# A change to a kernel

A Trainium2 kernel in raw Bass. Each change is traced through the code before it is run; then its result is given, and at the end why.

## The inputs

From the reference program:

~~~python
D_MODEL = 1024
BATCH = 1
SEQ = 256
DEPTH = 1
D_MIX = 1024
HG_HEADS = 4
HG_KDIM = 128
HG_VDIM = 128
HG_WIDTH = HG_HEADS * HG_VDIM
HG_CHUNK = 64
SW_HEADS = 4
SW_HDIM = 64
SW_WIDTH = SW_HEADS * SW_HDIM
SW_PATTERNS = ((128, 1), (512, 4), (2048, 16))
SW_BLOCK = 128
RK_HEADS = 4
RK_HDIM = 64
RK_WIDTH = RK_HEADS * RK_HDIM
RK_DECAY_LORA = 64
RK_AAA_LORA = 64
RK_MV_LORA = 32
RK_GATE_LORA = 128
RK_GN_EPS = 64e-5
HG_IN = 4 * HG_WIDTH
SW_IN = 3 * SW_WIDTH
RK_IN = 3 * RK_WIDTH + RK_DECAY_LORA + RK_AAA_LORA + RK_GATE_LORA
N_IN = HG_IN + SW_IN + RK_IN
D_FF = 2816
CONV_W = 3
PLE_DIM = 256
NORM_EPS = 1e-6
MEM_LEN = 256
EPS = 1e-6
NEG_INF = -1e30
CONV_WIDTH = 512
CONV_KERNEL = 31
NSA_HEADS = 8
HEAD_DIM = 64
NSA_WIDTH = NSA_HEADS * HEAD_DIM
NSA_KV_GROUPS = 2
HEADS_PER_GROUP = NSA_HEADS // NSA_KV_GROUPS
KV_WIDTH = NSA_KV_GROUPS * HEAD_DIM
MIX_WIDTH = CONV_WIDTH + NSA_WIDTH
ROT_DIM = HEAD_DIM // 4
ROPE_THETA = 500000.0
CMP_BLOCK = 32
CMP_STRIDE = 16
def setup_inputs(seed=0):
    out = dict(first_inputs(seed))
    for name, value in second_inputs(seed + 1).items():
        if name != "x":
            out[name + "_2"] = value
    return out
def setup_inputs(seed=0):
    import zlib
    import numpy as np
    out = dict(_drawn_inputs(seed))
    spreads = {}
    factors = {'norm_mix_g': 3.71,
     'norm_ffn_g': 4.109,
     'norm_ple_g': 8.0,
     'final_norm_g': 2.787,
     'hgrn_gnorm_g': 7.196,
     'rwkv_w2': 8.0,
     'rwkv_a0': 4.623,
     'rwkv_a2': 5.119,
     'rwkv_k_k': 6.656,
     'rwkv_k_a': 4.307,
     'rwkv_ln_w': 8.0,
     'rwkv_ln_b': 8.0,
     'ffn_conv_b': 4.439,
     'mix_norm_g_2': 5.917,
     'conv_dw_b_2': 3.35,
     'conv_ln_g_2': 6.249,
     'conv_ln_b_2': 7.512,
     'cmp_pos_2': 8.0,
     'cmp_b1_2': 8.0,
     'cmp_b2_2': 8.0,
     'mem_q_norm_g_2': 8.0,
     'mem_kv_norm_g_2': 8.0,
     'peer_norm_g_2': 8.0,
     'peer_w_q_2': 4.173,
     'peer_sub_keys_2': 4.145,
     'peer_u_2': 4.582,
     'peer_v_2': 4.157,
     'final_norm_g_2': 2.823}
    for name, (base, spread) in spreads.items():
        noise = np.random.default_rng([zlib.crc32(name.encode()), seed]).standard_normal(out[name].shape)
        drawn = base * np.exp(spread * noise) if base else spread * noise
        out[name] = jnp.asarray(drawn.astype(out[name].dtype))
    for name, factor in factors.items():
        out[name] = (out[name] * factor).astype(out[name].dtype)
    return out
~~~

## The kernel

This version passes the check below. Parts that the changes do not touch are left out, as marked.

~~~python
import concourse.bass as bass
import numpy as np
from concourse import mybir
from contextlib import ExitStack
F32 = mybir.dt.float32
F32R = mybir.dt.float32r
BF16 = mybir.dt.bfloat16
I32 = mybir.dt.int32
U32 = mybir.dt.uint32
ALU = mybir.AluOpType
ACT = mybir.ActivationFunctionType
AX = mybir.AxisListType
P = 128
T = 256
TT = T // P
D = 1024
KD = D // P
CW = 512
UNIT = 1024
UNITS = 4
# ... lines 21 to 30 left out
CONV_K, CONV_T = 31, 4
# ... lines 32 to 42 left out
EARLY_SELECT, EARLY_GATES = 36, 32
EARLY = EARLY_SELECT + EARLY_GATES
# ... lines 45 to 63 left out
for _name, _count in (("w_in feature", 5), ("w_in token", 3), ("mem_k", 2), ("mem_v", 2), ("w_out", 2), ("ffn_up", 11), ("ple_proj, ffn_down", 6),
                      ("ple_gate", 2), ("w_in_2 token", 3), ("w_in_2 feature", 2), ("w_out_2", 2), ("mem_q", 2), ("mem_o", 2), ("peer_q", 4), ("peer early u", EARLY // 4),
                      ("peer early v", EARLY // 4), ("peer", (P - EARLY) // 2 + 1)):
# ... lines 67 to 86 left out
    first = []
# ... lines 88 to 113 left out
class Lane:
    def __init__(self, sem, chained):
        self.sem, self.chained, self.n, self.steps, self.known = sem, chained, 0, [], {}
        self.strand, self.last = "main", {"main": 0}
    def now(self):
        return (self.sem, self.last[self.strand])
    def wait(self, *needs):
        for need in needs:
# ... lines 122 to 124 left out
            if self.known.get(id(sem), 0) < value:
                self.known[id(sem)] = value
                self.steps.append(lambda e, sem=sem, value=value: e.wait_ge(sem, value))
    def do(self, f, *needs, own=None):
# ... lines 129 to 132 left out
        self.last[self.strand] = self.n
        self.steps.append(lambda e: f(e).then_inc(self.sem, 1))
        return self.now()
    def quiet(self, f, *needs):
        self.wait(*needs)
        self.steps.append(f)
    def emit(self, e):
        for step in self.steps:
# ... lines 141 to 147 left out
    def take(self, n=1):
        lo, count = self.range[self.strand]
        turn = self.turn[self.strand]
        if n == 2 and turn % 2:
            turn += 1
        at = lo + turn % count
        assert not self.closed & set(range(at, at + n))
        self.turn[self.strand] = turn + n
        needs = [x for b in range(at, at + n) for x in self.free[b]]
        return at, self.pairs[at // 2][:, at % 2 * 512:(at % 2 + n) * 512], needs
    def release(self, at, n, *tokens):
        for b in range(at, at + n):
            self.free[b] = tokens
def build(nc, stream, cols, rows, consts0, consts1, consts2, x, mem, positions, small_w, cmp_w1, cmp_w2, peer_keys, p_t, out):
    ctx = ExitStack()
    with ctx:
        def sb(name, shape, dt=F32):
            return ctx.enter_context(nc.sbuf_tensor(name, shape, dt))
        def sem(name):
            return ctx.enter_context(nc.semaphore(name))
# ... lines 168 to 174 stand in the diff
        col = sb("col", [P, N_COLS])
        row = sb("row", [P, D])
        ident_iota = sb("ident_iota", [P, 2 * P])
        picks = sb("picks", [P, 3, T])
        ss = sb("ss", [P, 40])
        ident, iota = ident_iota[:, 0:P], ident_iota[:, P:2 * P]
        ps_chunk = [ctx.enter_context(nc.psum_tensor(f"ps_chunk{i}", [P, 1024], F32)) for i in range(2)]
        ps_misc = ctx.enter_context(nc.psum_tensor("ps_misc", [P, 4, 512], F32))
        misc = ps_misc[:, :, :].rearrange("p b n -> p (b n)")
        banks = Banks([ps_chunk[0][:, :], ps_chunk[1][:, :], misc[:, 0:1024], misc[:, 1024:2048]])
        s_w = [sem(f"s_w{i}") for i in range(UNITS)]
        s_hi1, s_hi = sem("s_hi1"), sem("s_hi")
        s_lo1, s_lo = sem("s_lo1"), sem("s_lo")
        s_use1, s_use = sem("s_use1"), sem("s_use")
        s_ev = sem("s_ev")
        s_out = sem("s_out")
        pe = Lane(sem("s_pe"), False)
        dve = Lane(sem("s_dve"), True)
        act = Lane(sem("s_act"), True)
        pool = Lane(sem("s_pool"), True)
# ... lines 195 to 198 left out
        def r(plan, name):
            at, n = plan[name]
            return row[:, at:at + n]
# ... lines 202 to 222 left out
        def fence():
            totals = [lane.now() for lane in work] + [(s_use, UNITS * chunk_at[0]), (s_ev, chunk_at[0])]
# ... lines 225 to 227 left out
        def mm(out, lhsT, rhs, start=True, stop=True):
            return lambda e: e.matmul(out, lhsT, rhs, start=start, stop=stop, skip_group_check=True)
# ... lines 230 to 273 left out
        through = []
# ... lines 275 to 289 left out
        def feed(e):
            def put(q, u):
                src = stream[u, :, :] if isinstance(u, int) else stream[bass.ds(u, 1), :, :].rearrange("a p n -> p (a n)")
                e.dma_start(raw[q][:, :], src).then_inc(s_w[q], 16)
            for q in range(UNITS):
                put(q, q)
            with e.Fori(1, chunk_at[0]) as i:
                for q in range(UNITS):
                    e.wait_ge(s_lo1, i * UNITS + (q + 1 - UNITS))
                    e.wait_ge(s_lo, i * UNITS + (q + 1 - UNITS))
                    put(q, i * UNITS + q)
        sp.steps.append(feed)
        def over_chunks(lane, first, count, body):
            def run(e):
                n, end = first, first + count
                while n < end and (n == first or n % 2):
                    body(e, n % 2, n, n // 2)
                    n += 1
                pairs = (end - n) // 2
                if pairs > 1:
                    with e.Fori(0, pairs) as i:
                        for slot in range(2):
                            body(e, slot, i * 2 + (n + slot), i + n // 2)
                    n += 2 * pairs
                while n < end:
                    body(e, n % 2, n, n // 2)
                    n += 1
            lane.steps.append(run)
        widths = {STREAM["w_in token"][0] + 2: RK_H * RK_N, STREAM["w_in_2 token"][0] + 1: 280}
        def split_hi(e, q, n, width=CW):
            e.wait_ge(s_w[q], n * 16 + 16)
            for part, used_up, made in ((0, s_use1, s_hi1), (1, s_use, s_hi)):
                if not isinstance(n, int) or UNITS * n + q >= 2:
                    e.wait_ge(used_up, n * UNITS + (q - 1))
                s = slice(part * CW, part * CW + width)
                e.activation(w_hi[q % 2][:, s], raw[q][:, s], ACT.Copy).then_inc(made, 1)
        def split_lo(e, q, n, parts=(0, 1), width=CW):
            for part, high, made in [((0, s_hi1, s_lo1), (1, s_hi, s_lo))[i] for i in parts]:
                e.wait_ge(high, n * UNITS + (q + 1))
                s = slice(part * CW, part * CW + width)
                e.tensor_tensor(w_lo[q % 2][:, s], raw[q][:, s], w_hi[q % 2][:, s].bitcast(F32),
                                ALU.subtract).then_inc(made, 1)
        halves_of_unit = ((0, s_lo1, s_use1), (1, s_lo, s_use))
        split_ahead = [1]
        def split_chunks(first, count, act_hooks=(), dve_hooks=(), more=0, ahead=2, act_lead={}, dve_lead={}):
            begin = split_ahead[0]
            split_ahead[0] = ahead
            for lane, split, hooks, lead in ((act, split_hi, act_hooks, act_lead), (dve, split_lo, dve_hooks, dve_lead)):
# ... lines 338 to 355 left out
                def run(e, body=body, split=split, hooks=hooks):
                    body(e, first, 0, False, begin)
                    n, end = first + 1, first + count + min(more, 1)
                    pairs = (end - n) // 2
                    if pairs > 2:
                        for _ in range(2):
                            body(e, n, (n - 1) % 2, True)
                            n += 1
                        with e.Fori(0, pairs - 1) as i:
                            for s in range(2):
                                body(e, i * 2 + (n + s), (n + s - 1) % 2, True)
                        n += 2 * (pairs - 1)
                    while n < end:
                        body(e, n, (n - 1) % 2, True)
                        n += 1
                    if more:
                        with e.Fori(0, more - 1) as i:
                            body(e, i + n, 0, False)
                    else:
                        for hook in hooks:
                            if hook:
                                hook(e, (n - 1) % 2, n - 1)
                        for q in range(1, ahead):
                            split(e, q, n)
# ... lines 380 to 382 left out
        def product3(e, o, stationary, moving, start, stop, low_x=None):
            for i, (a, b) in enumerate(((0, 0), (1, 0), (0, 1)) if low_x is None else ((0, 0), (0, 1), (1, 0))):
                if i == 2 and low_x is not None:
                    e.wait_ge(*low_x)
                last = e.matmul(o, stationary[a], moving[b], start=start and i == 0, stop=stop and i == 2,
                                skip_group_check=True)
            return last
        def high_x(e, o, w, k, start):
            for i, a in enumerate(w):
                e.matmul(o, a[:, k * P:(k + 1) * P], x_hi[:, k, :], start=start and i == 0, stop=False,
                         skip_group_check=True)
        def low_x(e, o, w, tiles, made):
            for k in tiles:
                e.wait_ge(*made[k][1])
                last = e.matmul(o, w[0][:, k * P:(k + 1) * P], x_lo[:, k, :], start=False, stop=k == KD - 1,
                                skip_group_check=True)
# ... lines 399 to 403 left out
        def multiply(name, token_major, by_k=(), between=None):
# ... lines 405 to 407 left out
            def first_two(e, slot, n):
# ... lines 409 to 415 left out
                for o, w in units:
                    for part, _, used_up in halves_of_unit:
                        low_x(e, o, w, range(4 * part, 4 * part + 4), by_k).then_inc(used_up, 1)
            def last_unit(e, slot, n):
                q = UNITS - 1
                w = (w_hi[q % 2], w_lo[q % 2])
                for t in range(TT):
                    for part, made, used_up in halves_of_unit:
# ... lines 424 to 429 left out
                        if t == TT - 1:
                            last.then_inc(used_up, 1)
# ... lines 432 to 435 left out
            def body(e, slot, n, half):
                room(e, n)
                fresh = isinstance(n, int) and n == first and by_k
                for q in range(UNITS):
# ... lines 440 to 447 left out
                    for part, made, used_up in halves_of_unit:
# ... lines 449 to 463 left out
                        last.then_inc(used_up, 1)
# ... lines 465 to 477 left out
        def woven_products(u, n, q, part, some, token_major, ps, left, x_made=None, tile_end=False):
            width = widths.get(n, CW)
            w = (w_hi[u % 2], w_lo[u % 2])
            _, made, used_up = halves_of_unit[part]
            def run(e):
                e.wait_ge(made, u + 1)
                if token_major:
                    if q == 0 and part == 0 and n:
                        e.wait_ge(*left[some])
                    k = 2 * q + part
                    if x_made:
                        e.wait_ge(*x_made[k][0])
                    last = product3(e, ps[:, some * CW:some * CW + width],
                                    [x[:, k, some * P:(some + 1) * P] for x in (x_hi, x_lo)],
                                    [a[:, part * CW:part * CW + width] for a in w], k == 0, k == KD - 1,
                                    x_made[k][1] if x_made else None)
                else:
                    if q % 2 == 0 and part == 0 and some == 0 and n:
                        e.wait_ge(*left[q // 2])
                    for k in range(4 * part + 2 * some, 4 * part + 2 * some + 2):
                        last = product3(e, ps[:, q * T:(q + 1) * T],
                                        [a[:, k * P:(k + 1) * P] for a in w],
                                        [x[:, k, :] for x in (x_hi, x_lo)], k == 0, k == KD - 1)
                if some:
                    last.then_inc(used_up, 1)
                elif tile_end:
                    last.then_inc(s_tile, 1)
            pe.quiet(run)
        def woven_first_two(u, ps, left, by_k, i):
            units = [(ps[:, q * T:(q + 1) * T], (w_hi[q], w_lo[q])) for q in range(2)]
            def high(e):
# ... lines 509 to 516 left out
            def low(e):
# ... lines 518 to 521 left out
        def woven_first_halves(u, ps, left, by_k, i):
            units = [(ps[:, q * T:(q + 1) * T], (w_hi[q], w_lo[q])) for q in range(2)]
            def high(which, tiles):
                def run(e):
                    if which[0] == 0 and tiles[0] == 0 and u:
                        e.wait_ge(*left)
                    for k in tiles:
                        e.wait_ge(*by_k[k][0])
                        for q in which:
                            o, w = units[q]
                            if k % 4 == 0:
                                e.wait_ge(halves_of_unit[k // 4][1], u + q + 1)
                            high_x(e, o, w, k, k == 0 and q == 0)
                return run
            def low(q, part):
                def run(e):
                    o, w = units[q]
                    low_x(e, o, w, range(4 * part, 4 * part + 4), by_k).then_inc(halves_of_unit[part][2], 1)
# ... lines 540 to 542 left out
        def dense(first, count, token_major, evac, *needs, by_k=(), pairs=1, func=lambda n: ACT.Copy, midway=None,
# ... lines 544 to 550 left out
            def evacuate(u):
                n, q = divmod(u, UNITS)
                width = widths.get(n, CW)
                for b in ((0, 1) if token_major and q == UNITS - 1 else (q // 2,) if not token_major and q % 2 else ()):
                    s = slice(b * CW, b * CW + width)
                    left = (s_eva, s_ev)[b]
                    def run(e, s=s, left=left, **scaled):
                        e.wait_ge(s_use, u + 1)
                        e.activation(evac(n)[:, s], ps_chunk[n % pairs][:, s], func(n), **scaled).then_inc(left, 1)
                    def by_token(e, s=s, left=left):
                        e.wait_ge(s_use, u + 1)
                        e.tensor_tensor(evac(n)[:, s].rearrange("p (k t) -> p k t", t=T),
                                        ps_chunk[n % pairs][:, s].rearrange("p (k t) -> p k t", t=T),
                                        scale[0].unsqueeze(1).broadcast_to([P, CW // T, T]),
                                        ALU.mult).then_inc(s_scaled if func(n) != ACT.Copy else left, 1)
# ... lines 566 to 612 left out
        def dense_again(first, end):
            split_up_to[0], dense_end[0] = UNITS * first + split_ahead[0], UNITS * end + 1
            split_ahead[0] = 1
            pool.wait((s_lo1, split_up_to[0]))
# ... lines 617 to 628 left out
        def copy_hook(first, dst):
            def hook(e, slot, m):
                e.wait_ge(s_use, m * UNITS + UNITS)
                at = m - first
                e.activation(dst(at) if isinstance(at, int) else dst(bass.ds(at, 1)), ps_chunk[slot][:, :],
                             ACT.Copy).then_inc(s_ev, 1)
# ... lines 635 to 743 left out
        def into_x(src, k, gain, needs):
            pieces = [src[:, i * T:(i + 1) * T] for i in range(src.shape[1] // T)]
            high = [act.do(lambda e, i=i, piece=piece: e.activation(x_hi[:, k + i, :], piece, ACT.Copy, scale=gain(k + i)),
# ... lines 747 to 811 left out
        def add_projection(name, by_k=()):
# ... lines 813 to 816 left out
            def add(e, slot, m):
                if m == first:
                    e.wait_ge(s_use, m * UNITS + UNITS)
                    e.tensor_tensor(h[:, :, 0:CW], h[:, :, 0:CW],
                                    ps_chunk[slot][:, :].rearrange("p (t n) -> p t n", t=TT), ALU.add).then_inc(s_ev, 1)
# ... lines 822 to 824 left out
                for t in range(TT):
                    e.wait_ge(*((s_tile, tile), (s_use, m * UNITS + UNITS))[t])
# ... lines 827 to 829 left out
                e.sem_inc(s_ev, 1)
# ... lines 831 to 839 left out
        def woven_projection(name, order, x_parts, needs, gain=None, turn_at=(0, 0)):
# ... lines 841 to 846 left out
            def first_half(e):
                e.wait_ge(s_use, first * UNITS + end_0)
                e.tensor_tensor(h[:, :, 0:CW], h[:, :, 0:CW],
                                ps_chunk[first % 2][:, :].rearrange("p (t n) -> p t n", t=TT), ALU.add).then_inc(s_ev, 1)
# ... lines 851 to 855 left out
            def second_half(e):
# ... lines 857 to 859 left out
                for t in range(TT):
                    e.wait_ge(*((s_tile, tile), (s_use, first * UNITS + 2 * UNITS))[t])
# ... lines 862 to 866 left out
                e.sem_inc(s_ev, 1)
            for i, (chunk, q) in enumerate(order):
# ... lines 869 to 871 left out
                for part, some in ((0, 0), (1, 0), (0, 1), (1, 1)) if last else ((0, 0), (0, 1), (1, 0), (1, 1)):
                    if chunk == 0:
# ... lines 874 to 876 left out
                        pe.wait(*x_parts[q, some])
# ... lines 878 to 923 left out
        def split_second():
            if split_ahead[0] == 1:
                dve.wait((s_lo1, UNITS * chunk_at[0] + 1))
# ... lines 927 to 929 left out
        def second_unit():
            assert split_ahead[0] == 1
            n, split_ahead[0] = chunk_at[0], 2
            def second_low():
                dve.wait((s_lo1, UNITS * n + 1))
# ... lines 935 to 979 left out
        def second_high(e):
            e.wait_ge(s_w[1], 16)
            e.wait_ge(s_hi1, 1)
            e.wait_ge(s_hi, 1)
            for part, made in ((0, s_hi1), (1, s_hi)):
                s = slice(part * CW, (part + 1) * CW)
                e.tensor_copy(w_hi[1][:, s], raw[1][:, s]).then_inc(made, 1)
# ... lines 987 to 1150 left out
        def rwkv():
# ... lines 1152 to 1277 left out
            halves = [slice(0, 4), slice(4, 8)]
# ... lines 1279 to 1420 left out
        def dense_chunks():
            later = {8: lambda: load("k1", lora, small_w), 12: lambda: load("k1", k1, consts1),
# ... lines 1423 to 1465 left out
        dve.wait((s_lo1, dense_end[0]))
# ... lines 1467 to 1469 left out
        def ffn(added):
# ... lines 1471 to 1478 left out
            def newest_tap(e, slot, m):
                i = m - first
                e.wait_ge(s_use, m * UNITS + UNITS)
# ... lines 1482 to 1489 left out
            def older_taps(e, slot, m):
# ... lines 1491 to 1503 left out
                e.sem_inc(s_ev, 1)
# ... lines 1505 to 1510 left out
            def gated(e, slot, m):
                i = m - first
                e.wait_ge(s_silu, i + 1)
                if not isinstance(i, int) or i > 1:
                    e.wait_ge(s_gl, i - 1)
                gv = GV[:, slot, :].rearrange("p (a t) -> p a t", a=2)
                e.tensor_tensor(gv, UC[:, slot, 0:2, :], UC[:, slot, 2:4, :], ALU.mult).then_inc(s_gv, 1)
                e.wait_ge(s_gv, i + 1)
                e.tensor_copy(GT_hi[:, bass.ds(i * 2, 2), :], gv).then_inc(s_gt, 1)
            def low_parts(e):
                def one(i, slot):
                    e.wait_ge(s_gt, i + 1)
                    e.tensor_tensor(GT_lo[:, bass.ds(i * 2, 2), :], GV[:, slot, :].rearrange("p (a t) -> p a t", a=2),
                                    GT_hi[:, bass.ds(i * 2, 2), :].bitcast(F32), ALU.subtract).then_inc(s_gl, 1)
# ... lines 1525 to 1542 left out
        def ffn_down(GT_hi, GT_lo, s_gl, first, count, into_p):
            pe.wait(into_p, *[x for b in range(4, 8) for x in banks.free[b]])
            places["ple"] = cut(2 * D)
            def rows_of(e, u, x, k, out, begin, end):
                for half, made, used_up in halves_of_unit:
# ... lines 1548 to 1551 left out
                    last.then_inc(used_up, 1)
# ... lines 1553 to 1564 left out
            act.wait((s_use, UNITS * first + 2))
# ... lines 1566 to 1572 left out
            dve.wait((s_use1, UNITS * (first + count)))
            sums = [[half_sum(t, 0) for t in range(TT)]]
            dve.wait((s_use, UNITS * (first + count)))
            sums.append([half_sum(t, 1) for t in range(TT)])
            dve.quiet(lambda e: e.sem_inc(s_ev, count), sums[1][-1])
# ... lines 1578 to 1581 left out
        def ple_and_norm(added):
# ... lines 1583 to 1615 left out
            halves = [slice(0, CW), slice(CW, D)]
            def hook(e, slot, m):
                at = m - first
                if at == 0:
                    e.wait_ge(s_use, m * UNITS + UNITS)
# ... lines 1621 to 1625 left out
                    e.sem_inc(s_ev, 1)
            def gated_sum(t):
                def run(e):
                    cols = halves[0]
                    e.wait_ge(s_gate_0, t + 1)
                    e.tensor_tensor(gate[:, t, cols], gate[:, t, cols], ple[:, t, cols], ALU.mult).then_inc(s_ple, 1)
                    e.wait_ge(s_ple, t + 1)
                    e.tensor_tensor(h[:, t, cols], h[:, t, cols], gate[:, t, cols], ALU.add).then_inc(s_ple_sum[t], 1)
                return run
            def first_gains(e, slot, m):
                if m == first:
                    cols = halves[0]
                    for t in range(TT):
                        e.wait_ge(s_ple_sum[t], 1)
                        e.tensor_tensor(xn[:, t, cols], h[:, t, cols], row[:, cols], ALU.mult).then_inc(s_gain, 1)
# ... lines 1641 to 1674 left out
            act.quiet(lambda e: e.sem_inc(s_ev, 1), gate_made[1])
# ... lines 1676 to 1778 left out
        def conv_module(Z2, first, x_parts):
# ... lines 1780 to 1789 left out
            made, summed = [], [None] * CONV_T
            def taps_by_pe():
                used_up = [None, None]
# ... lines 1793 to 1889 left out
        def nsa(Z2, first, causal, seen, seen_add, inv, pos_raw, cmpw1, cmpw2, begin, x_parts):
# ... lines 1891 to 1933 left out
            def queries():
# ... lines 1935 to 1939 left out
                two_pi, high = 2 * np.pi, 6.28125
# ... lines 1941 to 2104 left out
        def memory(added, *ends):
# ... lines 2106 to 2166 left out
            dve.wait((s_lo1, dense_end[0]))
            ends = [lane.now() for lane in work]
            return added_by["mem_o"], *ends
        def peer_select(added, *ends):
# ... lines 2171 to 2180 left out
            AU, BASE = cut(2, T), cut(2, T)
            PK = cut(3, T)
# ... lines 2183 to 2252 left out
            low, lower = BASE[:, 1, :], AU[:, 0, :]
# ... lines 2254 to 2279 left out
            rest = PK[:, 2, :]
# ... lines 2281 to 2297 left out
        s_gel, s_own, s_hih, s_hid = (sem(n) for n in ("s_gel", "s_own", "s_hih", "s_hid"))
        gel = [row[:, s * T:(s + 1) * T] for s in range(4)]
        u_early = UNITS * STREAM["peer early u"][0]
        chunk_early = STREAM["peer early u"][0]
        def u_products(e, b, w, u, tiles, part):
            _, made, used_up = halves_of_unit[part]
            e.wait_ge(made, u + 1)
            for k in tiles:
                last = product3(e, ps_chunk[b][:, 0:T], [a[w][:, k * P:(k + 1) * P] for a in (w_hi, w_lo)],
                                [x[:, k, :] for x in (x_hi, x_lo)], k == 0, k == KD - 1)
            if k % 4 == 3:
                last.then_inc(used_up, 1)
        def bank_left(e, i):
            if not isinstance(i, int) or i > 1:
                e.wait_ge(s_gel, i - 1)
        def early_gelu(e, q, i):
            e.wait_ge(s_use, i + (u_early + 1))
            if not isinstance(i, int) or i > 1:
                e.wait_ge(s_spill[q % 2], (i - q) * 8 + (q // 2) * 16)
            e.activation(gel[q % 2], ps_chunk[q % 2][:, 0:T], ACT.Gelu_apprx_tanh).then_inc(s_gel, 1)
            e.wait_ge(s_gel, i + 1)
            dst = early[i, :, :] if isinstance(i, int) else early[bass.ds(i, 1), :, :].rearrange("a p n -> p (a n)")
            e.dma_start(dst, gel[q % 2]).then_inc(s_spill[q % 2], 16)
# ... lines 2321 to 2323 left out
        def fetch(e, q, c=0):
            i = c * 4 + q
            src = early[i, :, :] if isinstance(i, int) else early[bass.ds(i, 1), :, :].rearrange("a p n -> p (a n)")
            e.dma_start(gel[(q + 2) % 4], src).then_inc(s_back[q % 4], 16)
        def early_rows():
# ... lines 2329 to 2348 left out
            def pool_rows(e):
# ... lines 2350 to 2354 left out
                for q in range(2):
                    split_lo(e, q, chunk_early + EARLY // 4)
            pe.steps.append(lambda e: tensor_rows(e, False))
            pool.wait((s_lo1, u_early + 1), (s_lo, u_early + 1))
            pool.steps.append(pool_rows)
            return activation_rows, tensor_rows
        def peer_gates():
            phase("peer", ("arena", [P, P * T], F32))
            G = places["arena"][:, :].rearrange("p (s n) -> p s n", n=4 * P)
            hot = [xn[:, 0, 512 * s:512 * s + 512].bitcast(BF16).rearrange("p (t q n) -> p t q n", t=4, n=P) for s in range(2)]
            gated_hot = [a.bitcast(BF16).rearrange("p (t q n) -> p t q n", t=4, n=P)
                         for a in (xn[:, 1, 0:768], picks[:, :, :].rearrange("p q n -> p (q n)"))]
            s_hot, s_gated, s_made, s_kept = (sem(n) for n in ("s_hot", "s_gated", "s_made", "s_kept"))
            groups = T // 4
            def loop(e, body):
                for g in range(4):
                    body(e, g, g)
                with e.Fori(1, groups // 4) as i:
                    for g in range(4):
                        body(e, i * 4 + g, g)
            def after(e, s, n, back):
                if not isinstance(n, int) or n >= back:
                    e.wait_ge(s, n - (back - 1))
            def hot_body(e, n, g):
# ... lines 2379 to 2381 left out
                def of_group(a, q):
                    return a.rearrange("p g t q -> p g (t q)")[:, n if isinstance(n, int) else bass.ds(n, 1), :].rearrange(
                        *(("p m -> p m",) if isinstance(n, int) else ("p g m -> p (g m)",))).bitcast(BF16).rearrange(
# ... lines 2385 to 2395 left out
            def made_body(e, n, g):
# ... lines 2397 to 2399 left out
                for i in range(4):
                    for piece in range(3):
                        last = e.matmul(ps_misc[:, g % 2, i * P:(i + 1) * P], hot[g % 2][:, i, 1, :],
                                        gated_hot[g % 2][:, i, piece, :], start=piece == 0, stop=piece == 2)
                last.then_inc(s_made, 1)
            def kept_body(e, n, g):
                e.wait_ge(s_made, n + 1)
                o = G[:, n, :] if isinstance(n, int) else G[:, bass.ds(n, 1), :].rearrange("p a n -> p (a n)")
                e.activation(o, ps_misc[:, g % 2, :], ACT.Copy).then_inc(s_kept, 1)
            def eight_rows(c, group, row):
                for q in range(2 * UNITS):
                    for g in (2 * q, 2 * q + 1):
                        group(c * 16 + g, g % 4)
                    for part in range(2):
                        row(c, q, part)
            def tensor_gates(e):
                def row(c, q, part):
                    i = c * 8 + (EARLY_SELECT + q)
                    if part == 0:
                        bank_left(e, i)
                    u_products(e, q % 2, q % 2, c * 8 + (u_early + EARLY_SELECT + q), range(4 * part, 4 * part + 4), part)
                group = lambda n, g: made_body(e, n, g)
                eight_rows(0, group, row)
                with e.Fori(1, EARLY_GATES // 8) as c:
                    eight_rows(c, group, row)
            def activation_gates(e):
                def row(c, q, part):
                    if part == 0:
                        ahead(e, q % 4, c * 2 + (EARLY_SELECT // 4 + q // 4), None)
                    else:
                        early_gelu(e, q, c * 8 + (EARLY_SELECT + q))
# ... lines 2431 to 2433 left out
                eight_rows(0, group, row)
                with e.Fori(1, EARLY_GATES // 8) as c:
                    eight_rows(c, group, row)
            dve.steps.append(lambda e: loop(e, hot_body))
            pe.steps.append(tensor_gates)
            act.steps.append(activation_gates)
            for lane in work:
                lane.wait((s_kept, groups))
        def peer_experts():
            v_chunk = STREAM["peer early v"][0]
            v0 = UNITS * v_chunk
            first, count = STREAM["peer"]
            chunk_at[0] = first + count
            u0 = UNITS * first
            rest = P - EARLY
            G = places["arena"][:, :].rearrange("p (t i) -> p t i", i=P)
            own = [xn[:, 1, s * T:(s + 1) * T] for s in range(2)]
            s_tile_0 = sem("s_tile_0")
            def v_unit(e, b, w, i, u, begin=False):
                e.wait_ge(s_hid, i + 1)
                for half, made, used_up in halves_of_unit:
                    e.wait_ge(made, u + 1)
                    for t in range(TT):
                        last = product3(e, ps_misc[:, 2 * t + half, :],
# ... lines 2458 to 2477 stand in the diff
                            last.then_inc(s_tile_0, 1)
                    last.then_inc(used_up, 1)
            def gate_row(e, b, slot, i, row_of_i=None):
                at = i if row_of_i is None else row_of_i
                g = G[:, :, at] if isinstance(at, int) else G[:, :, bass.ds(at, 1)].rearrange("p t a -> p (t a)")
                e.tensor_tensor(own[b], gel[slot], g, ALU.mult).then_inc(s_own, 1)
                e.wait_ge(s_own, i + 1)
                e.tensor_copy(hid_hi[:, b, :], own[b]).then_inc(s_hih, 1)
                e.wait_ge(s_hih, i + 1)
                e.tensor_tensor(hid_lo[:, b, :], own[b], hid_hi[:, b, :].bitcast(F32), ALU.subtract).then_inc(s_hid, 1)
            def tensor_early(e):
                def two(c, begin=False):
                    for q in range(2):
                        v_unit(e, q, q, c * 2 + q, c * 2 + (v0 + q), begin=begin and q == 0)
                two(0, True)
                with e.Fori(1, EARLY // 2) as c:
                    two(c)
            def activation_early(e):
                def four(c, end=False):
                    for q in range(UNITS):
                        begin = isinstance(c, int) and c == 0
                        if not (begin and q == 0):
                            split_hi(e, q, c + v_chunk)
                            if not (end and q):
                                e.wait_ge(s_own, c * 4 + q)
                                if begin and q < 3:
                                    e.wait_ge(s_spill[q - 1], EARLY // 2 * 16)
                                fetch(e, q + 1, c)
                four(0)
                with e.Fori(1, EARLY // 4 - 1) as c:
                    four(c)
                four(EARLY // 4 - 1, True)
            def vector_early(e):
                def four(c):
                    for q in range(UNITS):
                        begin = isinstance(c, int)
                        if not begin or q >= 2:
                            e.wait_ge(s_use, c * 4 + (v0 + q - 1))
                        if begin and q < 2:
                            e.wait_ge(s_gel, EARLY - 1 + q)
                            gate_row(e, q, q, q, EARLY - 2 + q)
                            continue
                        e.wait_ge(s_back[(q + 2) % 4], (c * 16 + 16) if q >= 2 else c * 16)
                        gate_row(e, q % 2, q, c * 4 + q, c * 4 + (q - 2))
                        if begin and q == 2:
                            e.wait_ge(s_lo1, v0 + 2)
                            e.wait_ge(s_lo, v0 + 2)
                        split_lo(e, q, c + v_chunk)
# ... lines 2526 to 2586 stand in the diff
            scratch = [[row[:, halves[t]] for t in range(TT)],
                       [xn[:, 1, halves[1]], picks[:, 0:2, :].rearrange("p q n -> p (q n)")]]
            for half in range(2):
                for t in range(TT):
                    squared[half, t] = act.do(lambda e, t=t, half=half: e.activation(
                        scratch[half][t], h[:, t, halves[half]], ACT.Square,
                        accum_out=ss[:, 2 * half + t:2 * half + t + 1]), added[half, t], own=False)
            first_sum = dve.do(lambda e: e.tensor_scalar(ss[:, BIAS:BIAS + TT], ss[:, 0:TT], 1.0 / D, EPS, ALU.mult, ALU.add),
                               squared[0, 0], squared[0, 1])
            gained = [dve.do(lambda e, t=t: e.tensor_tensor(hg[t][:, halves[0]], h[:, t, halves[0]], gain[:, halves[0]],
                                                            ALU.mult), own=False) for t in range(TT)]
            roots = [act.do(lambda e, t=t: e.activation(ss[:, ROOT + t:ROOT + t + 1], ss[:, 2 + t:3 + t], ACT.Sqrt,
                                                        scale=1.0 / D, bias=half_bias(t)), first_sum, squared[1, t], own=False)
                     for t in range(TT)]
            inverse = dve.do(lambda e: e.reciprocal(ss[:, INV:INV + TT], ss[:, ROOT:ROOT + TT]), *roots)
            act.wait(inverse, *gained)
            dve.wait(inverse)
            scaled = []
            for t in range(TT):
                done = act.do(lambda e, t=t: e.activation(hg[t][:, halves[0]], hg[t][:, halves[0]], ACT.Copy,
                                                          scale=ss[:, INV + t:INV + t + 1]), own=False)
                sp.wait(done)
                sp.steps.append(lambda e, t=t: e.dma_start(out[t * P:(t + 1) * P, halves[0]], hg[t][:, halves[0]]).then_inc(
                    s_out, 16))
                done = dve.do(lambda e, t=t: e.scalar_tensor_tensor(
                    out=hg[t][:, halves[1]], in0=h[:, t, halves[1]], scalar=ss[:, INV + t:INV + t + 1],
                    in1=gain[:, halves[1]], op0=ALU.mult, op1=ALU.mult), own=False)
                scaled.append(done)
                sp_out[0] += 32
            for t in range(TT):
                act.quiet(lambda e, t=t: e.dma_start(out[t * P:(t + 1) * P, halves[1]], hg[t][:, halves[1]]).then_inc(
# ... lines 2618 to 2646 left out
def feature_units(w):
    return w.reshape(KD, P, -1, P).transpose(2, 1, 0, 3).reshape(-1, P, UNIT)
# ... lines 2649 to 2655 left out
def lay_out(a):
# ... lines 2657 to 2677 left out
    for name, (first, count) in STREAM.items():
# ... lines 2679 to 2681 left out
    u = a["peer_u_2"][0].reshape(P, P, KD, P).transpose(0, 3, 2, 1).reshape(P, P, UNIT)
    v = a["peer_v_2"][0].reshape(P, P, D)
    peer = stream[UNITS * STREAM["peer early u"][0]:]
    peer[0:EARLY], peer[EARLY:2 * EARLY] = u[:EARLY], np.roll(v[:EARLY], 2, 0)
    rest = peer[2 * EARLY:]
    rest[0:2 * (P - EARLY):2] = u[EARLY:]
# ... lines 2688 to 2732 left out
~~~

## The check

Each version is built for the chip and then run in the instruction-level simulator with its race detector on. The run must end, and the outputs must be finite and agree with the reference within bounds. A version can fail by a data race, a semaphore race, a deadlock, NaN or inf, wrong values, a read of memory that it has not written, or a refusal by the build. The simulator fills memory that was never written with NaN and refuses most reads of bytes that still belong to an earlier tile.

## Change 1, to the kernel above

~~~diff
--- before.py
+++ after.py
@@ -168,7 +168,8 @@
         raw = [sb(f"raw{i}", [P, UNIT]) for i in range(UNITS)]
         w_hi = [sb(f"w_hi{i}", [P, UNIT], F32R) for i in range(2)]
         w_lo = [sb(f"w_lo{i}", [P, UNIT], F32R) for i in range(2)]
-        x_hi, x_lo = sb("x_hi", [P, KD, T], F32R), sb("x_lo", [P, KD, T], F32R)
+        x_both = sb("x_both", [P, 2, KD, T], F32R)
+        x_hi, x_lo = x_both[:, 0, :, :], x_both[:, 1, :, :]
         hid_hi, hid_lo = sb("hid_hi", [P, 2, T], F32R), sb("hid_lo", [P, 2, T], F32R)
         h = sb("h", [P, TT, D])
         xn = sb("xn", [P, TT, D])
@@ -2458,20 +2459,20 @@
                                         [x[:, b, t * P:(t + 1) * P] for x in (hid_hi, hid_lo)],
                                         [a[w][:, half * CW:(half + 1) * CW] for a in (w_hi, w_lo)], begin, False)
                     last.then_inc(used_up, 1)
-            def v_last(e, b, w, i, u):
+            def v_last(e, b, w, i):
                 tokens = [slice(t * P, (t + 1) * P) for t in range(TT)]
                 def times(t, half, x, weights, stop=False):
                     return e.matmul(ps_misc[:, 2 * t + half, :], x[:, b, tokens[t]],
                                     weights[w][:, half * CW:(half + 1) * CW], start=False, stop=stop, skip_group_check=True)
-                for half, high, low, used_up in ((0, s_hi1, s_lo1, s_use1), (1, s_hi, s_lo, s_use)):
+                for half, high, low, used_up in ((0, s_v_high1, s_lo1, s_v_done1), (1, s_v_high, s_lo, s_v_done)):
                     e.wait_ge(s_hih, i + 1)
-                    e.wait_ge(high, u + 1)
+                    e.wait_ge(high, rest)
                     for t in range(TT):
                         times(t, half, hid_hi, w_hi)
                     e.wait_ge(s_hid, i + 1)
                     for t in range(TT):
                         times(t, half, hid_lo, w_hi)
-                    e.wait_ge(low, u + 1)
+                    e.wait_ge(low, u0 + 2 * rest + 2)
                     for t in range(TT):
                         last = times(t, half, hid_hi, w_lo, True)
                         if half and t == 0:
@@ -2526,61 +2527,152 @@
                 four(0)
                 with e.Fori(1, EARLY // 4) as c:
                     four(c)
-            def unused(e, u):
-                e.wait_ge(s_lo, u + 1)
-                e.wait_ge(s_use, u)
-                e.sem_inc(s_use1, 1)
-                e.sem_inc(s_use, 1)
+            s_u_high1, s_u_high, s_v_high1, s_v_high = (sem(n) for n in ("s_u_high1", "s_u_high", "s_v_high1", "s_v_high"))
+            s_u_wide1, s_u_wide, s_u_done1, s_u_done = (sem(n) for n in ("s_u_wide1", "s_u_wide", "s_u_done1", "s_u_done"))
+            s_v_done1, s_v_done, s_cross, s_summed = (sem(n) for n in ("s_v_done1", "s_v_done", "s_cross", "s_summed"))
+            u_high, u_wide, u_done = (s_u_high1, s_u_high), (s_u_wide1, s_u_wide), (s_u_done1, s_u_done)
+            v_high, v_done, low_made = (s_v_high1, s_v_high), (s_v_done1, s_v_done), (s_lo1, s_lo)
+            cross = [xn[:, 1, 512 + s * T:512 + (s + 1) * T] for s in range(2)]
+            halves = [slice(half * CW, (half + 1) * CW) for half in range(2)]
+            def later(j, back):
+                return not isinstance(j, int) or j >= back
             def tensor_rest(e):
-                def u_row(b, j):
-                    bank_left(e, j + EARLY)
-                    for part in range(2):
-                        u_products(e, b, 0, j * 2 + u0, range(4 * part, 4 * part + 4), part)
+                def wide_products(b, j):
+                    if later(j, 2):
+                        e.wait_ge(s_summed, j - 1)
+                    else:
+                        e.wait_ge(s_gel, EARLY)
+                    for half in range(2):
+                        e.wait_ge(u_high[half], j + 1)
+                        for k in range(4 * half, 4 * half + 4):
+                            last = e.matmul(ps_chunk[b][:, 0:2 * T], w_hi[0][:, k * P:(k + 1) * P], x_both[:, :, k, :],
+                                            start=k == 0, stop=False, skip_group_check=True)
+                        last.then_inc(u_wide[half], 1)
+                def narrow_products(b, j):
+                    for half in range(2):
+                        e.wait_ge(low_made[half], j * 2 + (u0 + 1))
+                        for k in range(4 * half, 4 * half + 4):
+                            last = e.matmul(ps_chunk[b][:, 0:T], w_lo[0][:, k * P:(k + 1) * P], x_hi[:, k, :],
+                                            start=False, stop=k == KD - 1, skip_group_check=True)
+                        last.then_inc(u_done[half], 1)
                 def v_row(b, j):
-                    v_unit(e, b, 1, j + EARLY, j * 2 + (u0 + 3))
-                u_row(0, 0)
-                unused(e, u0 + 1)
-                u_row(1, 1)
-                v_row(0, 0)
+                    e.wait_ge(s_hid, j + (EARLY + 1))
+                    for half in range(2):
+                        e.wait_ge(low_made[half], j * 2 + (u0 + 4))
+                        for t in range(TT):
+                            last = product3(e, ps_misc[:, 2 * t + half, :],
+                                            [x[:, b, t * P:(t + 1) * P] for x in (hid_hi, hid_lo)],
+                                            [a[1][:, halves[half]] for a in (w_hi, w_lo)], False, False)
+                        last.then_inc(v_done[half], 1)
+                for j in range(2):
+                    wide_products(j, j)
+                    narrow_products(j, j)
                 with e.Fori(1, rest // 2) as m:
                     for b in range(2):
-                        u_row(b, m * 2 + b)
-                        v_row(1 - b, m * 2 + (b - 1))
-                unused(e, u0 + 2 * rest)
-                v_last(e, 1, 1, P - 1, u0 + 2 * rest + 1)
-            def gelu(e, b, j):
-                e.wait_ge(s_use, j * 2 + (u0 + 1))
-                e.wait_ge(s_own, j + (EARLY - 1))
-                e.activation(gel[b], ps_chunk[b][:, 0:T], ACT.Gelu_apprx_tanh).then_inc(s_gel, 1)
-            def gated(e, b, j):
-                e.wait_ge(s_gel, j + (EARLY + 1))
-                gate_row(e, b, b, j + EARLY)
-            def row_pairs(split, work_on_row):
-                def run(e):
-                    def pair(m):
-                        for b in range(2):
-                            split(e, 2 * b + 1, m + first)
-                            split(e, (2 * b + 2) % 4, m + (first + b))
-                            work_on_row(e, b, m * 2 + b)
-                    split(e, 0, first)
-                    pair(0)
-                    with e.Fori(1, rest // 2) as m:
-                        pair(m)
-                    split(e, 1, first + rest // 2)
-                return run
+                        wide_products(b, m * 2 + b)
+                        v_row(b, m * 2 + (b - 2))
+                        narrow_products(b, m * 2 + b)
+                v_row(0, rest - 2)
+                v_last(e, 1, 1, P - 1)
+            def activation_rest(e):
+                def u_highs(j, q, n):
+                    e.wait_ge(s_w[q], n * 16 + 16)
+                    for half in range(2):
+                        if later(j, 1):
+                            e.wait_ge(u_wide[half], j)
+                            e.wait_ge(low_made[half], j * 2 + (u0 - 1))
+                        else:
+                            e.wait_ge((s_use1, s_use)[half], u0 - 1)
+                        e.activation(w_hi[0][:, halves[half]], raw[q][:, halves[half]], ACT.Copy).then_inc(u_high[half], 1)
+                def v_highs(j, q, n):
+                    e.wait_ge(s_w[q], n * 16 + 16)
+                    for half in range(2):
+                        if later(j, 1):
+                            e.wait_ge(v_done[half], j)
+                        else:
+                            e.wait_ge((s_use1, s_use)[half], u0)
+                        e.activation(w_hi[1][:, halves[half]], raw[q][:, halves[half]], ACT.Copy).then_inc(v_high[half], 1)
+                def cross_out(b, j):
+                    e.wait_ge(s_u_done, j + 1)
+                    if later(j, 2):
+                        e.wait_ge(s_summed, j - 1)
+                    e.activation(cross[b], ps_chunk[b][:, T:2 * T], ACT.Copy).then_inc(s_cross, 1)
+                def gelu(b, j):
+                    e.wait_ge(s_summed, j + 1)
+                    e.activation(gel[b], gel[b], ACT.Gelu_apprx_tanh).then_inc(s_gel, 1)
+                def row(b, j, q, n, nn):
+                    cross_out(1 - b, j - 1)
+                    gelu(1 - b, j - 1)
+                    u_highs(j + 1, (q + 2) % 4, nn)
+                    v_highs(j - 1, q + 1, n)
+                u_highs(0, 0, first)
+                u_highs(1, 2, first)
+                row(1, 1, 2, first, first + 1)
+                with e.Fori(1, rest // 2 - 1) as m:
+                    row(0, m * 2, 0, m + first, m + first)
+                    row(1, m * 2 + 1, 2, m + first, m + (first + 1))
+                m = rest // 2 - 1
+                row(0, 2 * m, 0, first + m, first + m)
+                cross_out(0, rest - 2)
+                gelu(0, rest - 2)
+                v_highs(rest - 2, 3, first + m)
+                cross_out(1, rest - 1)
+                gelu(1, rest - 1)
+                v_highs(rest - 1, 1, first + m + 1)
+            def vector_rest(e):
+                def u_lows(j, q, some=(0, 1)):
+                    for half in some:
+                        e.wait_ge(u_high[half], j + 1)
+                        if later(j, 1):
+                            e.wait_ge(u_done[half], j)
+                        e.tensor_tensor(w_lo[0][:, halves[half]], raw[q][:, halves[half]],
+                                        w_hi[0][:, halves[half]].bitcast(F32), ALU.subtract).then_inc(low_made[half], 1)
+                def v_lows(j, q):
+                    for half in range(2):
+                        e.wait_ge(v_high[half], j + 1)
+                        e.tensor_tensor(w_lo[1][:, halves[half]], raw[q][:, halves[half]],
+                                        w_hi[1][:, halves[half]].bitcast(F32), ALU.subtract).then_inc(low_made[half], 1)
+                def unused(q, n):
+                    e.wait_ge(s_w[q], n * 16 + 16)
+                    for half in range(2):
+                        e.wait_ge(low_made[half], n * UNITS + q)
+                        e.sem_inc(low_made[half], 1)
+                def summed(b, j):
+                    e.wait_ge(s_u_done, j + 1)
+                    e.wait_ge(s_cross, j + 1)
+                    e.wait_ge(s_own, EARLY + j - 1 if isinstance(j, int) and j > 1 else EARLY if isinstance(j, int) else
+                              j + (EARLY - 1))
+                    e.tensor_tensor(gel[b], ps_chunk[b][:, 0:T], cross[b], ALU.add).then_inc(s_summed, 1)
+                def gated(b, j):
+                    e.wait_ge(s_gel, j + (EARLY + 1))
+                    gate_row(e, b, b, j + EARLY)
+                def row(b, j, q):
+                    u_lows(j, q, (0,))
+                    summed(1 - b, j - 1)
+                    u_lows(j, q, (1,))
+                    gated(1 - b, j - 1)
+                    v_lows(j - 1, q + 1)
+                u_lows(0, 0)
+                unused(1, first)
+                row(1, 1, 2)
+                with e.Fori(1, rest // 2) as m:
+                    for b in range(2):
+                        row(b, m * 2 + b, 2 * b)
+                summed(1, rest - 1)
+                unused(0, first + rest // 2)
+                gated(1, rest - 1)
+                v_lows(rest - 1, 1)
             have_gain = load("gain_2", xn[:, 0, :], rows[3:4, :].broadcast_to([P, D]))
             pe.steps += [tensor_early, tensor_rest]
-            act.steps += [activation_early, row_pairs(split_hi, gelu)]
-            dve.steps += [vector_early, row_pairs(split_lo, gated)]
+            act.steps += [activation_early, activation_rest]
+            dve.steps += [vector_early, vector_rest]
             prepare_root()
             gain, hg = xn[:, 0, :], [raw[2 + t][:, :] for t in range(TT)]
-            halves = [slice(0, CW), slice(CW, D)]
             dve.wait(have_gain, *[(s_w[2 + t], 16 * (first + count)) for t in range(TT)])
             act.wait((s_own, P))
-            of_row = u0 + 2 * rest + 2
             added = {}
-            for half, t, done in ((0, 0, (s_use1, of_row)), (0, 1, (s_use1, of_row)), (1, 0, (s_tile_0, 1)),
-                                  (1, 1, (s_use, of_row))):
+            for half, t, done in ((0, 0, (s_v_done1, rest)), (0, 1, (s_v_done1, rest)), (1, 0, (s_tile_0, 1)),
+                                  (1, 1, (s_v_done, rest))):
                 added[half, t] = dve.do(lambda e, t=t, half=half: e.tensor_tensor(
                     h[:, t, halves[half]], h[:, t, halves[half]], ps_misc[:, 2 * t + half, :], ALU.add), done, own=False)
             squared = {}
~~~

### Trace

1. Hunks in order.
   - SBUF: `x_hi`, `x_lo` become slices of `x_both [P,2,KD,T]`, with the same total bytes.
   - `v_last`: the argument `u` goes. It waits on `s_v_high*` at `rest` and on `s_lo*` at `u0+2*rest+2`, and increments `s_v_done*`.
   - Rest phase: twelve new semaphores, `cross` in `xn[:,1,512:1024]`, new PE/ACT/DVE programs over `ps_chunk[b][:,0:512]`, `gel[0:2]`, `w_hi/w_lo[0]` (u) and `[1]` (v). `unused` moves from PE to DVE.
   - Tail: three of the four adds wait on `s_v_done*` at `rest`. `halves` is defined earlier with the same slices.

2. Constants. EARLY=68, rest=60, 30 pairs, 31 chunks. The u of row j is unit 2j. The old `v_row` used `j*2+(u0+3)`, so the v of row j is unit 2j+3, and units 1 and 120 are unused. Raw slots: u even 0, u odd 2; v even 3, v odd 1.

3. Are slots and chunks right in `activation_rest`? `u_highs(0,0,first)` and `u_highs(1,2,first)` match. `row(1,1,2,first,first+1)` gives u row 2 in slot 0 of chunk first+1 (unit 4) and v row 0 in slot 3 (unit 3). In the middle, m=10: `row(0,20,0,..)` gives u row 21 slot 2 (unit 42) and v row 19 slot 1 (unit 41), chunk first+10. `row(1,21,2,..)` gives u row 22 slot 0 chunk first+11 (unit 44) and v row 20 slot 3 (unit 43). At the end: u row 59 slot 2 chunk first+29 (unit 118), v row 57 slot 1 (117), v 58 slot 3 (119), v 59 slot 1 chunk first+30 (121). All agree.

4. `s_lo*` counts on DVE: `u_lows(0)` u0+1, `unused(1,first)` u0+2, `u_lows(1)` u0+3, `v_lows(0)` u0+4, `u_lows(2)` u0+5, `v_lows(1)` u0+6. PE waits `j*2+(u0+1)` and `j*2+(u0+4)`: for j=0, 1 and 4; for j=1, 3 and 6. At the end `v_lows(58)` makes u0+120, `unused(0,..)` waits for exactly that and makes 121, and `v_lows(59)` makes 122, which is the `v_last` threshold. Does `sem_inc` overtake an engine increment? `wait_ge(low_made[half], n*UNITS+q)` stands before it. The `s_w` wait in `unused` keeps `feed` from issuing a second load into a slot whose first load is in flight.

5. `feed` waits for `s_lo*` at unit-3, so each slot is reloaded only after its low part was made. The low part follows the ACT high read. Units 122 and 123 need u0+119 and u0+120, which both come. The tail waits `s_w[2]`, `s_w[3]` at 16*(first+count).

6. Overwrites of weights. `u_highs(j)` waits `u_wide[half] >= j` (PE has read w_hi[0]) and `low_made >= j*2+(u0-1)` (`u_lows(j-1)` has read it). For j=0 it waits for the use count u0-1, so unit u0-2 is done. `u_lows(j)` waits `u_done[half] >= j`. `v_highs(j)` waits `v_done >= j`, and that PE row itself waited for `v_lows(j-1)`. For j=0 it waits u0, unit u0-1 done. No open reader remains.

7. PSUM. ps_chunk[b][:,0:512] fp32 is 2048 bytes, one bank. `wide_products` starts at k=0 over all 512 columns, so both halves are overwritten; `narrow_products` adds only onto columns 0:256, whose bits that start set. Columns: w_hi·x_hi, then w_hi·x_lo; plus w_lo·x_hi, and `summed` adds the cross half. These are the three products of `product3`. Can ACT and DVE read the bank together? The Trainium skill's PSUM page makes that an error even for two reads. `cross_out(j)` waits `s_u_done >= j+1`, and `summed(j)` waits `s_cross >= j+1`, so they are sequential. PE's next start there, row j+2, waits `s_summed >= j+1`. The first two rows wait `s_gel >= 68`, after the last early Gelu read. No collision.

8. The operand `x_both[:, :, k, :]` is [128,2,256]: partition from dim 0, 512 moving columns, within the TensorE limit. The output is a flat [128,512]. Element count and order match; whether the builder wants equal rank is not printed. `summed` has one PSUM and one SBUF input, which VectorE may take. The PSUM page forbids only two PSUM tensor inputs.

9. `gel`, `cross`, `hid`. `summed(0,0)` waits `s_own >= 68`, so the early reads of `gel[0]` are done. In the loop the wait is j+67, for j=1 68; the last call, j=59, waits 126, which `gated(57)` made. `gelu` waits `s_summed`, and `gated` waits `s_gel` j+69. `cross[b]` is rewritten after `s_summed >= j-1`. Its bytes 512:768 were in `gated_hot[0]`, closed by `lane.wait((s_kept, groups))`; `own` ends at 512. `gated(j-1)` rewrites hid slot (j-1)%2 after `s_u_done >= j`, i.e. after narrow(j-1). PE issued `v_row(j-3)` before it, and the TensorE page has matmuls complete in program order. For j-1=0 the same covers early row 66.

10. Deadlock at the start. ACT `u_highs(1)` needs wide(0) and `u_lows(0)`; both need only `u_highs(0)`. DVE `u_lows(1)` needs `u_high` 2 and narrow(0). `summed(0)` needs `cross_out(0)`, next on ACT. `gated(0)` needs `gelu(0)`. ACT `u_highs(2)` needs wide(1) and low u0+3, made before `v_lows(0)`. `v_highs(0)` then releases `v_lows(0)`. PE wide(2) has `s_summed` 1 and `u_high` 3, `v_row(0)` has hid 69 and low u0+4, and narrow(2) needs `u_lows(2)`, which needs narrow(1).

11. A middle trip, j: DVE `v_lows(j-1)` needs `v_highs(j-1)`, which needs `v_row(j-2)`. That sits on PE after wide(j), whose inputs are `u_high` j+1 and `summed(j-2)`. ACT's preceding `u_highs(j+1)` needs wide(j) and `u_lows(j)`, already past on DVE. No back edge.

12. The end: `v_row(58)` needs hid 127 and low u0+120. `v_highs(59)` needs `v_done` 59, from `v_row(58)`. `v_last` needs hid 128, `v_high` 60 and low u0+122. `s_v_done*` ends at 59+1=60, the tail's threshold. `s_use*` stops at u0, and no printed later wait asks more. A `fence` for UNITS*chunk_at would also have exceeded the old u0+122.

13. Tail buffers: ACT's Square writes `row` and `xn[:,1,512:]` after `s_own` 128 and the DVE adds, which follow `summed(59)`. Twelve semaphores are added; the total cannot be formed from the printed lines.

14. The forecast is a pass. The riskiest new access is the split reading of one PSUM bank by ACT and DVE, closed by `e.wait_ge(s_cross, j + 1)`. What stays open is the builder's view of the 3-D moving operand and the semaphore total.

Verdict before the run: it passes the check (chance of passing: 84 in 100).

### Result

The version passed the check. It also gave the right result on a Trainium2 chip.

## Why change 1 passed

A near version failed with a data race:

~~~text
PsumBankConflict: PSUM bank conflict (core 0): Activation READ(ps_chunk0) and the earlier PE WRITE(ps_chunk0) both use PSUM bank 0, partitions 0-31, and nothing orders them: the earlier instruction is PE instruction #7826 and engine Activation is only synchronized with PE instructions through #7818.
Prior Instruction I-6629 :  PE Matmult out=[dt.float32@ps_chunk0_set:[[1024, 128], [1, 256]]] in=[dt.float32r@x_both_set+1792:[[4096, 128], [1, 256]], dt.float32r@w_lo0_set+896:[[1024, 128], [1, 128]]] start_tensor_calc=False stop_tensor_calc=True tile_size=(128, 128) tile_position=(0, 0)  update:S[s_u_done]++1
[cut]
~~~

From that version to this one:

~~~diff
--- before.py
+++ after.py
@@ -2594,5 +2594,5 @@
                         e.activation(w_hi[1][:, halves[half]], raw[q][:, halves[half]], ACT.Copy).then_inc(v_high[half], 1)
                 def cross_out(b, j):
-                    e.wait_ge(s_u_wide, j + 1)
+                    e.wait_ge(s_u_done, j + 1)
                     if later(j, 2):
                         e.wait_ge(s_summed, j - 1)
@@ -2602,11 +2602,10 @@
                     e.activation(gel[b], gel[b], ACT.Gelu_apprx_tanh).then_inc(s_gel, 1)
                 def row(b, j, q, n, nn):
+                    cross_out(1 - b, j - 1)
                     gelu(1 - b, j - 1)
                     u_highs(j + 1, (q + 2) % 4, nn)
-                    cross_out(b, j)
                     v_highs(j - 1, q + 1, n)
                 u_highs(0, 0, first)
                 u_highs(1, 2, first)
-                cross_out(0, 0)
                 row(1, 1, 2, first, first + 1)
                 with e.Fori(1, rest // 2 - 1) as m:
@@ -2615,12 +2614,13 @@
                 m = rest // 2 - 1
                 row(0, 2 * m, 0, first + m, first + m)
+                cross_out(0, rest - 2)
                 gelu(0, rest - 2)
+                v_highs(rest - 2, 3, first + m)
                 cross_out(1, rest - 1)
-                v_highs(rest - 2, 3, first + m)
                 gelu(1, rest - 1)
                 v_highs(rest - 1, 1, first + m + 1)
             def vector_rest(e):
-                def u_lows(j, q):
-                    for half in range(2):
+                def u_lows(j, q, some=(0, 1)):
+                    for half in some:
                         e.wait_ge(u_high[half], j + 1)
                         if later(j, 1):
@@ -2648,6 +2648,7 @@
                     gate_row(e, b, b, j + EARLY)
                 def row(b, j, q):
+                    u_lows(j, q, (0,))
                     summed(1 - b, j - 1)
-                    u_lows(j, q)
+                    u_lows(j, q, (1,))
                     gated(1 - b, j - 1)
                     v_lows(j - 1, q + 1)
~~~

The easiest place to break is the shared bank. `wide_products` and `narrow_products` both write `ps_chunk[b]`: wide fills columns 0:512 (2048 bytes, one bank), while narrow adds into 0:256. `cross_out` reads only T:2T, which narrow never touches. That makes it look safe to read once `s_u_wide` arrives.

The rule comes from the Trainium skill's PSUM page and the message: two engines may not use one bank and quadrant unordered, even at disjoint columns. Here `e.wait_ge(s_u_done, j + 1)` in `cross_out` closes it, because `s_u_done` is incremented by narrow's last matmul. `summed` waits for `s_cross` before its own read. The next `start` in that bank waits for `s_summed`.

The near version waited on `s_u_wide`. Its message names the PE write with `w_lo0_set+896` (7*128) and `x_both_set+1792` (7*256). That is k=7 of `narrow_products`, carrying `s_u_done`++, against an Activation read of `ps_chunk0`. Activation was synchronized only through #7818, eight before #7826, which fits the eight narrow matmuls. The reader is likely `cross_out`, since the message does not print the Activation instruction. The row is likely 0, where no `v_row` stands between. The near version on a chip is not run.

The trace in hindsight. The forecast was right. Step 7 decided it: `cross_out(j)` waits `s_u_done >= j+1` and `summed(j)` waits `s_cross >= j+1`, so PE, ACT and DVE take the bank in turn. It also named the rule that the near version broke, though it posed the hazard as ACT against DVE rather than against narrow's PE writes. The pass settles both doubts left in steps 8, 13 and 14: the build accepts `x_both[:, :, k, :]` against the flat [128,512] output, and the twelve added semaphores fit. Those two rested on unprinted builder behaviour and totals, and were stated as open.

To carry over. When a change lets one matmul fill a whole PSUM bank and later matmuls add to part of it, check that another engine's read of the untouched columns waits for the last write to that bank, or that the later matmuls wait for that read; it is not enough that the read waits for the write that made those columns.
